# A change to a kernel

A Trainium2 kernel in raw Bass. Each change is traced through the code before it is run; then its result is given, and at the end why.

## The inputs

From the reference program:

~~~python
D_MODEL = 1024
BATCH = 1
SEQ = 512
DEPTH = 1
DEC_BATCH = 1
DEC_SEQ = 512
PAST_LEN = 128
GRID_W = 64
ROPE_THETA = 10000.0
Q_BLOCK = 128
RMS_EPS = 1e-6
GQA_HEADS = 8
GQA_KV_HEADS = 2
GQA_HEAD_DIM = 64
MLA_HEADS = 8
MLA_Q_LORA = 256
MLA_KV_LORA = 128
MLA_NOPE = 64
MLA_ROPE = 32
MLA_V = 64
D_GQA_OUT = GQA_HEADS * GQA_HEAD_DIM
D_MLA_OUT = MLA_HEADS * MLA_V
D_MIX = D_GQA_OUT + D_MLA_OUT
IN_SPLITS = (
    GQA_HEADS * GQA_HEAD_DIM,
    GQA_KV_HEADS * GQA_HEAD_DIM,
    GQA_KV_HEADS * GQA_HEAD_DIM,
    MLA_Q_LORA,
    MLA_KV_LORA,
    MLA_ROPE,
)
D_IN = sum(IN_SPLITS)
N_EXPERTS = 16
CAPACITY_FACTOR = 2
D_FF_EXPERT = 1024
kernel_name = "hybrid_gqa_mla_ec_moe_encoder"
_drawn_inputs = setup_inputs
def setup_inputs(seed: int = 0) -> dict:
    key = jax.random.key(seed)
    ks = jax.random.split(key, 24)
    f32 = jnp.float32
    def nrm(k, shape, fan_in):
        return jax.random.normal(k, shape, f32) * (fan_in ** -0.5)
    def gain(k, n):
        return 1.0 + 0.02 * jax.random.normal(k, (n,), f32)
    return {
        'x_prompt': jax.random.normal(ks[0], (BATCH, SEQ, D_MODEL), f32),
        'x_sample': jax.random.normal(ks[1], (DEC_BATCH, DEC_SEQ, D_MODEL), f32),
        'norm_attn': gain(ks[2], D_MODEL),
        'w_in': nrm(ks[3], (D_MODEL, D_IN), D_MODEL),
        'gqa_q_norm': gain(ks[4], GQA_HEAD_DIM),
        'gqa_k_norm': gain(ks[5], GQA_HEAD_DIM),
        'mla_q_a_norm': gain(ks[6], MLA_Q_LORA),
        'mla_w_uq': nrm(ks[7], (MLA_Q_LORA, MLA_HEADS * (MLA_NOPE + MLA_ROPE)), MLA_Q_LORA),
        'mla_q_nope_norm': gain(ks[8], MLA_NOPE),
        'mla_q_pe_norm': gain(ks[9], MLA_ROPE),
        'mla_kv_a_norm': gain(ks[10], MLA_KV_LORA),
        'mla_w_ukv': nrm(ks[11], (MLA_KV_LORA, MLA_HEADS * (MLA_NOPE + MLA_V)), MLA_KV_LORA),
        'mla_k_nope_norm': gain(ks[12], MLA_NOPE),
        'mla_k_pe_norm': gain(ks[13], MLA_ROPE),
        'out_norm_a': gain(ks[14], D_GQA_OUT),
        'out_norm_b': gain(ks[15], D_MLA_OUT),
        'w_o': nrm(ks[16], (D_MIX, D_MODEL), D_MIX),
        'norm_ffn': gain(ks[17], D_MODEL),
        'w_router': nrm(ks[18], (D_MODEL, N_EXPERTS), D_MODEL),
        'w_gate': nrm(ks[19], (N_EXPERTS, D_MODEL, D_FF_EXPERT), D_MODEL),
        'w_up': nrm(ks[20], (N_EXPERTS, D_MODEL, D_FF_EXPERT), D_MODEL),
        'w_down': nrm(ks[21], (N_EXPERTS, D_FF_EXPERT, D_MODEL), D_FF_EXPERT),
    }
def setup_inputs(seed=0):
    import zlib
    import numpy as np
    out = dict(_drawn_inputs(seed))
    spreads = {}
    factors = {'gqa_q_norm': 4.338,
     'gqa_k_norm': 3.893,
     'mla_q_a_norm': 3.763,
     'mla_q_nope_norm': 4.543,
     'mla_q_pe_norm': 6.606,
     'mla_k_nope_norm': 4.623,
     'mla_k_pe_norm': 7.026,
     'out_norm_a': 4.165,
     'out_norm_b': 4.308,
     'norm_ffn': 4.272}
    for name, (base, spread) in spreads.items():
        noise = np.random.default_rng([zlib.crc32(name.encode()), seed]).standard_normal(out[name].shape)
        drawn = base * np.exp(spread * noise) if base else spread * noise
        out[name] = __import__('jax').numpy.asarray(drawn.astype(out[name].dtype))
    for name, factor in factors.items():
        out[name] = (out[name] * factor).astype(out[name].dtype)
    return out
~~~

## The kernel

This version passes the check below. Parts that the changes do not touch are left out, as marked.

~~~python
from contextlib import ExitStack
import numpy as np
import concourse.bass as bass
from concourse import mybir
F32 = mybir.dt.float32
F32R = mybir.dt.float32r
U32 = mybir.dt.uint32
ALU = mybir.AluOpType
ACT = mybir.ActivationFunctionType
AX = mybir.AxisListType
P = 128
BANK = 512
EPS = 1e-6
SETS, SEQ, D = 2, 512, 1024
GRID_W, ROPE_THETA = 64, 10000.0
TS = SEQ // P
T = SETS * TS
KD = D // P
QH, KVH, HD = 8, 2, 64
MH, Q_LORA, KV_LORA, NOPE, PE_D, VD = 8, 256, 128, 64, 32, 64
# ... lines 21 to 33 left out
EXPERTS, FF = 16, 1024
# ... lines 35 to 38 left out
GU_CHUNKS, DOWN_CHUNKS = 8, 4
CHUNKS = GU_CHUNKS + DOWN_CHUNKS
GATE_UP = ("w_gate", "w_up")
SQUARE, QUARTERS = 32, 4
OUT_RING = 3
G_ATTN, G_QA, G_KVA, G_OUT, G_QN, G_KN, G_FFN, G_KN2, G_ROWS = 0, 8, 10, 11, 19, 20, 21, 29, 30
# ... lines 45 to 62 left out
class Phase:
# ... lines 64 to 67 left out
    def sem(self, name):
        self.sems.append(self.nc.alloc_semaphore(f"{name}_{self.suffix}"))
        return self.sems[-1]
# ... lines 71 to 76 left out
        self.engine, self.sem, self.n = engine, sem, 0
# ... lines 78 to 82 left out
def build(nc, a, out):
# ... lines 84 to 87 left out
    h2_dram = nc.dram_tensor("h2", [T * P, D], F32).ap()
# ... lines 89 to 92 left out
    with ExitStack() as ctx:
        sb = lambda name, shape, dt=F32: ctx.enter_context(nc.sbuf_tensor(name, shape, dt))
        ps = ctx.enter_context(nc.psum_tensor("ps", [P, 8, BANK], F32))
# ... lines 96 to 98 left out
        k["ident"] = sb("ident", [P, P])
# ... lines 100 to 107 left out
        k["gcol"] = sb("gcol", [P, G_ROWS])
# ... lines 109 to 116 left out
        class Map:
            def __init__(self, at):
                self.at = at
            def __call__(self, name, shape, dt=F32):
                free = int(np.prod(shape[1:])) * 4
                t = nc.alloc_sbuf_tensor_at(name, shape, dt, offset=self.at)
                self.at += (free + 63) // 64 * 64
                return t
# ... lines 125 to 130 left out
        rows = Map(arena)
# ... lines 132 to 182 left out
        bm.at = max(bm.at, weights_at + (KD + 4) * D * 4)
# ... lines 184 to 205 left out
        om = Map(weights_at)
        wo = {}
# ... lines 208 to 210 left out
        om = Map(w_in_end)
        wo["lo"] = om("wolo", [P, KD, D], F32R)
# ... lines 213 to 218 stand in the diff
        wo["othi"], wo["otlo"] = [om2("othi0", [P, KD, P], F32R)], [om2("otlo0", [P, KD, P], F32R)]
        wo["sq"] = om2("sqo", [P, D])
        wo["othi"].append(om2("othi1", [P, KD, P], F32R))
        wo["otlo"].append(om2("otlo1", [P, KD, P], F32R))
        wo["x1"] = [om2(f"x1_{i}", [P, D]) for i in range(2)]
# ... lines 224 to 236 stand in the diff
        mm = Map(arena)
        moe = {}
# ... lines 239 to 253 left out
        mm.at = w_in_end
# ... lines 255 to 269 left out
    x, xhi, xlo, chi, clo, sq, ra, small = (tp[n] for n in ("x", "xhi", "xlo", "chi", "clo", "sq", "ra", "small"))
    sqk, sqq, xb, xT = tp["sqk"], tp["sqq"], tp["xb"], tp["xT"]
    TURNED = 3
    heads = QH + KVH
    LAST = T - 1
# ... lines 275 to 284 left out
    sem = phase.sem
# ... lines 286 to 293 left out
    xt_ready, xhi_done, xlo_done = sem("xt_ready"), sem("xhi_done"), sem("xlo_done")
    lat_done, proj_done, row_copied, row_squared = (
        sem(n) for n in ("lat_done", "proj_done", "row_copied", "row_squared"))
# ... lines 297 to 301 left out
    rl_done, ra_done, rk_done, rb_done = sem("rl_done"), sem("ra_done"), sem("rk_done"), sem("rb_done")
# ... lines 303 to 320 left out
        first = NOPE + VD
# ... lines 322 to 419 left out
        at = 0
# ... lines 421 to 737 left out
                dve.scalar_tensor_tensor(out=w["rowlo"][:, i, :], in0=w_raw[:, i, 0:C_CQ], scalar=gain,
                                         in1=w["rowhi"][:, i, :].bitcast(F32), op0=ALU.mult, op1=ALU.subtract).then_inc(wlo_done, 1)
# ... lines 740 to 764 left out
            dve.tensor_scalar(k["gcol"][:, G_QN:G_QN + 1], k["gcol"][:, G_QN:G_QN + 1], float(QK) ** -0.5, None,
                              ALU.mult).then_inc(gcol_ready, 1)
# ... lines 767 to 847 left out
def attend(phase, project_signals, a, k, att, wo, ps, banks, o_dram, r_dram, wo_loaded):
# ... lines 849 to 854 left out
    NU = len(units)
# ... lines 856 to 882 left out
    PAIRS = NU // 2
    pthi, ptlo, ot = (att[n] for n in ("pthi", "ptlo", "ot"))
    sem = phase.sem
# ... lines 886 to 890 left out
    pj_stored, rk_done = project_signals["pj_stored"], project_signals["rk_done"]
    o_stored, r_stored, STORED = pj_stored[:OUT_RING], pj_stored[OUT_RING], 16
    r_loaded, MLA_STORED = project_signals["mla_stored"][2:4], 32
    wo_hi, wo_lo = sem("wo_hi"), sem("wo_lo")
# ... lines 895 to 960 left out
    def gpsimd_program(pool, row_roots, last_squares, query_roots, key_roots, row_norms, rotate_keys_pe, rotate_queries, rotate_keys, mla_parts, group_sums, acc_done):
        LAST = T - 1
# ... lines 963 to 978 left out
        def finish_rows():
# ... lines 980 to 994 left out
            pool.wait_ge(rk_done, T)
            add_halves(1)
            for part in mla_parts(LAST):
                part()
# ... lines 999 to 1007 stand in the diff
                  HEADS + QH: (2, TS * (HEADS - 2), 4), HEADS + QH + 1: (1, TS * (HEADS + QH), 6)}
# ... lines 1009 to 1143 left out
    def scalar_program(act, rows, queries, keys_values, o_high, o_squares, route_rest):
# ... lines 1145 to 1174 left out
        for u in range(NU + STEPS):
# ... lines 1176 to 1183 left out
            if 1 <= u <= NU:
# ... lines 1185 to 1188 left out
                act.activation(att["p"][v % 3][:], ps[:, S_BANKS[v % 3], :], ACT.Exp, bias=att["nmax"][:, v:v + 1],
                               accum_out=att["sum"][:, v:v + 1]).then_inc(exp_done, 1)
            if u == 2:
                keys_values(T - 1)
            if 0 <= u - 3 < NU:
# ... lines 1194 to 1197 left out
                act.activation(pthi[v // 2 % 2][:, :, pair_cols(v)],
                               ps[:, T_BANKS[v % 2], :].rearrange("p (a c) -> p a c", a=TS), ACT.Copy).then_inc(pthi_done, 1)
            if u == NU - 2:
                o_high(0, 0)
            elif u == NU + 1:
                o_high(0, 1)
# ... lines 1204 to 1210 stand in the diff
            dve.wait_ge(prep_hi, n + 1)
            src = ps[:, PREP, :]
            if h < QH and kind == "q":
                dst = qhi[g % 2]
                high, low = (slice(HD, P), slice(0, HD)) if second(kind, g) else (slice(0, HD), slice(HD, P))
                dve.scalar_tensor_tensor(out=dst[low, :], in0=src[high, :], scalar=float(HD) ** -0.5,
                                         in1=dst[high, :].bitcast(F32), op0=ALU.mult, op1=ALU.subtract).then_inc(prep_lo, 1)
# ... lines 1218 to 1222 left out
            elif bare(kind, g):
                part, gain = (slice(NOPE, P), G_KN2) if second(kind, g) else (slice(0, NOPE), G_KN)
                hi, lo = khi[buffer_of[g]], klo[buffer_of[g]]
                dve.scalar_tensor_tensor(out=lo[0:NOPE, :], in0=src[part, :], scalar=k["gcol"][part, gain:gain + 1],
                                         in1=hi[0:NOPE, :].bitcast(F32), op0=ALU.mult, op1=ALU.subtract).then_inc(prep_lo, 1)
# ... lines 1228 to 1230 left out
                dve.scalar_tensor_tensor(out=lo[0:QK, :], in0=src[0:QK, :], scalar=k["gcol"][0:QK, gain:gain + 1],
                                         in1=hi[0:QK, :].bitcast(F32), op0=ALU.mult, op1=ALU.subtract).then_inc(prep_lo, 1)
        LAST = T - 1
        prepare("k", 0)
        prepare("q", 0)
        for u in range(NU + STEPS):
# ... lines 1237 to 1255 left out
            elif u == 6:
                dve.wait_ge(rb_done, LAST)
                query_stats(LAST)
# ... lines 1259 to 1270 stand in the diff
    attend_signals = {"exp_done": exp_done, "ptlo_done": ptlo_done, "ot_copied": ot_copied,
                      "score_ready": score_ready, "prep_lo": prep_lo, "pt_ready": pt_ready, "wo_lo": wo_lo, "preps": len(preps),
# ... lines 1273 to 1275 left out
def load_chunk(sp, a, moe, raw_loaded, slot, name, e, i):
    dst = moe["raw"][slot][:].rearrange("p (k n) -> p k n", k=2)
    if isinstance(e, int) and e == 0 and name in GATE_UP:
        rows = a[name][0].rearrange("(b j k l) n -> l b j k n", b=QUARTERS, j=SQUARE, k=2)
# ... lines 1280 to 1287 left out
def route(phase, a, x_dram, k, wo, moe, ps, banks, o_dram, r_dram, out_rows, h2_rows, raw_loaded, attend_signals):
    exp_done, ptlo_done, ot_copied, score_ready, prep_lo, pt_ready, wo_lo, preps, ones_ready = (
        attend_signals[n] for n in ("exp_done", "ptlo_done", "ot_copied", "score_ready", "prep_lo", "pt_ready", "wo_lo", "preps", "ones_ready"))
    o_stored, STORED = attend_signals["o_stored"], 16
    o_loaded, MLA_STORED = attend_signals["mla_stored"][0:2], 32
    ORDER = [0, 1, 4, 5, 2, 6, 3, 7]
    PAIRS_DONE = [sum(1 for i in range(TS) if ORDER.index(i) <= j and ORDER.index(TS + i) <= j) for j in range(T)]
# ... lines 1295 to 1302 stand in the diff
    ss2, r2 = (lambda j: column(32, j)), (lambda j: column(40, j))
    lmax, lsum, lrec, nbias = (lambda j: column(48, j)), (lambda j: column(56, j)), (lambda j: column(64, j)), (lambda j: column(72, j))
# ... lines 1305 to 1310 stand in the diff
        return aff[t % TS % 2], slice(t // TS * 32, t // TS * 32 + EXPERTS)
    sem = phase.sem
    xr_loaded, W_LOADED = attend_signals["w_loaded"][0:3], 16
# ... lines 1314 to 1331 stand in the diff
        sp.dma_start(xr[j % 3][:], x_dram[t]).then_inc(xr_loaded[j % 3], 16)
# ... lines 1333 to 1335 left out
    def store_scaled(sp, u):
        sp.wait_ge(h2_done, u + 1)
        sp.dma_start(h2_rows[ORDER[u]], h2[u % 2][:]).then_inc(h2_stored[u % 2], 16)
# ... lines 1339 to 1368 left out
    def gpsimd_pieces(pool):
# ... lines 1370 to 1385 left out
        def rest():
            for i in range(2):
                pool.memset(aff[i][:], 0.0).then_inc(aff_cleared, 1)
# ... lines 1389 to 1396 stand in the diff
                u = j - 1
# ... lines 1398 to 1412 left out
    def tensor_pieces(pe):
# ... lines 1414 to 1421 left out
        def product(j, c):
            if c % GROUP_CHUNKS == 0:
                pe.wait_ge(otlo_done, 2 * j + c // GROUP_CHUNKS + 1)
            if j == 0 and c == 0:
                pe.wait_ge(exp_done, UNITS)
                pe.wait_ge(wo_lo, KD)
            elif j == 0 and c == GROUP_CHUNKS:
                pe.wait_ge(ptlo_done, UNITS)
            elif c == 0:
                pe.wait_ge(group_added, 2 * j)
            elif c == GROUP_CHUNKS:
                pe.wait_ge(x1_done, 2 * j)
            group = WO[c // GROUP_CHUNKS]
            for lhs, rhs in ((othi[j % 2], "hi"), (othi[j % 2], "lo"), (otlo[j % 2], "hi")):
                for n in range(2):
                    last = pe.matmul(group[n], lhs[:, c, :], wo[rhs][:, c, n * BANK:(n + 1) * BANK],
                                     start=(c % GROUP_CHUNKS == 0 and rhs == "hi" and lhs is othi[j % 2]),
                                     stop=(c % GROUP_CHUNKS == GROUP_CHUNKS - 1 and lhs is otlo[j % 2]))
            if c % GROUP_CHUNKS == GROUP_CHUNKS - 1:
                last.then_inc(wo_done, 1)
        def last_product(n, chunks):
            dst = WO[1][n]
            for c in chunks:
                if c == GROUP_CHUNKS and n == 0:
                    pe.wait_ge(otlo_done, 2 * LAST + 2)
                    pe.wait_ge(x1_done, 2 * LAST)
                for lhs, rhs in ((othi[LAST % 2], "hi"), (othi[LAST % 2], "lo"), (otlo[LAST % 2], "hi")):
                    last = pe.matmul(dst, lhs[:, c, :], wo[rhs][:, c, n * BANK:(n + 1) * BANK],
                                     start=(c == GROUP_CHUNKS and rhs == "hi" and lhs is othi[LAST % 2]),
                                     stop=(c == KD - 1 and lhs is otlo[LAST % 2]))
            if c == KD - 1:
                last.then_inc(wo_done, 1)
        def x_transposes(j, b):
            pe.wait_ge(x1_done, 2 * j + b + 1)
            if j:
                pe.wait_ge(x1t_copied, 2 * j - 1 + b)
            else:
                pe.wait_ge(ot_copied, ALL)
            for i in range(4):
# ... lines 1461 to 1482 stand in the diff
        def rest():
            for j in range(T):
                for c in range(KD if j < LAST else GROUP_CHUNKS):
# ... lines 1486 to 1492 left out
                    if j + 1 < T and c == KD - 1:
# ... lines 1494 to 1519 stand in the diff
                act.wait_ge(acc_done, j)
            else:
                act.wait_ge(otlo_done, 2)
            act.activation(osq[:], o[j % 2][:], ACT.Square).then_inc(osq_done, 1)
        def x_square(j):
            act.wait_ge(x1_done, 2 * j + 2)
            act.activation(sq[:], x1[j % 2][:], ACT.Square, accum_out=ss2(j)).then_inc(ss2_done, 1)
        def x_copies(j):
# ... lines 1528 to 1534 stand in the diff
            act.wait_ge(x1_done, 2 * LAST + n + 1)
# ... lines 1536 to 1550 stand in the diff
                act.wait_ge(h2_stored[j % 2], 16 * (j // 2))
            act.activation(h2[j % 2][:].rearrange("p (b c j) -> p b c j", b=QUARTERS, j=SQUARE),
                           x1[j % 2][:].rearrange("p (b j c) -> p b c j", b=QUARTERS, j=SQUARE), ACT.Copy, scale=r2(j)).then_inc(h2_scaled, 1)
        def rest():
            act.wait_ge(pt_ready, UNITS)
            for j in range(T):
                if j:
                    x_square(j - 1)
                    x_copies(j - 1)
# ... lines 1560 to 1565 stand in the diff
                    o_high(j + 1, 1)
# ... lines 1567 to 1572 left out
            scale_rows(LAST)
# ... lines 1574 to 1591 stand in the diff
            dve.tensor_scalar(sso(j), SS[:, 2 * j:2 * j + 2], 1.0 / C_K, EPS, ALU.mult, ALU.add).then_inc(sso_done, 1)
        def add_first(j):
# ... lines 1594 to 1596 left out
            for n in range(2):
                cols = slice(n * BANK, (n + 1) * BANK)
                dve.scalar_tensor_tensor(out=xr[j % 3][:, cols], in0=WO[0][n], scalar=ro(j)[:, 0:1],
                                         in1=xr[j % 3][:, cols], op0=ALU.mult, op1=ALU.add).then_inc(group_added, 1)
# ... lines 1601 to 1611 left out
        def add_second(j):
            dve.wait_ge(wo_done, 2 * j + 2)
            if j >= 2:
                dve.wait_ge(x1_stored[j % 2], 16 * (j // 2))
                dve.wait_ge(ss2_done, j - 1)
                dve.wait_ge(x1t_ready, 2 * (j - 1))
# ... lines 1618 to 1620 left out
            for n in range(2):
                cols = slice(n * BANK, (n + 1) * BANK)
                dve.wait_ge(group_added, 2 * j + n + 1)
# ... lines 1624 to 1637 stand in the diff
        def copy_pair(j):
            i = ORDER[j] % TS
            dve.wait_ge(at_ready, i + 1)
            dve.tensor_copy(k["affT"][:, i * P:(i + 1) * P], AT).then_inc(at_done, 1)
            dve.wait_ge(at_done, i + 1)
        def list_of(part, r):
            return k["gates"][:, part, 8 * r:8 * r + 8], k["idx8"][:, part, 8 * r:8 * r + 8]
        def largest(part, tokens, r, rows=None):
            values, _ = list_of(part, r)
            steps.did(dve.max(values, k["affT"][:, tokens] if rows is None else rows))
        def find(part, tokens, r, rows=None):
# ... lines 1649 to 1652 left out
        def top_eight(part, tokens, r, rows=None):
# ... lines 1654 to 1657 left out
            if r < CAP // 8 - 1:
                steps.did(dve.match_replace(left, values, left if rows is None else rows, -1.0))
# ... lines 1660 to 1666 stand in the diff
            place, step = k["places"][:, 0, :], k["places"][:, 1, :]
# ... lines 1668 to 1677 left out
        def rest():
            EARLY, LATE = slice(0, SEQ - P), slice(SEQ - P, SEQ)
# ... lines 1680 to 1687 stand in the diff
                    logit_bias(j - 1)
                    affinities(j - 1)
                add_first(j)
                if j and closes(j - 1):
# ... lines 1692 to 1699 stand in the diff
            affinities(LAST - 2)
# ... lines 1701 to 1714 left out
            top_eight(0, EARLY, 6)
# ... lines 1716 to 1730 stand in the diff
    raw, hi, lo = moe["raw"], moe["hi"], moe["lo"]
    xe, xehi, xelo, silu, h, hthi, htlo, y = (moe[n] for n in ("xe", "xehi", "xelo", "silu", "h", "hthi", "htlo", "y"))
    X, G, U, Y = (0, 1), (2, 3), (4, 5), (6, 7)
    LAST = EXPERTS - 1
# ... lines 1735 to 1737 left out
    merged, x1_stored, h2_stored, h2_done, rows_set = (
# ... lines 1739 to 1741 left out
    xt, idx4 = moe["xt"], moe["idx4"]
    PART = D // QUARTERS
    GATHERED = 16 * QUARTERS
# ... lines 1745 to 1752 left out
    def loads_of(e, j):
        parts = P // SQUARE
# ... lines 1755 to 1757 left out
    sem = phase.sem
    hi_done, lo_done, chunk_used = sem("hi_done"), sem("lo_done"), sem("chunk_used")
    route_ready, gates_ready, idx_ready = sem("route_ready"), sem("gates_ready"), sem("idx_ready")
    xe_loaded, xt_ready, xehi_done, xelo_done = sem("xe_loaded"), sem("xe_transposed"), sem("xehi_done"), sem("xelo_done")
# ... lines 1762 to 1768 stand in the diff
        need_split = sp.alloc_register("need_split")
        def load(e, j, name, of, i):
            sp.reg_mov(need_split, at(e, j) - RING + 1)
            sp.wait_ge(raw_loaded[0], 16)
# ... lines 1773 to 1778 stand in the diff
        with sp.Fori(2, EXPERTS) as e:
            for j in range(GU_CHUNKS):
# ... lines 1781 to 1786 left out
    def gpsimd_program(pool):
# ... lines 1788 to 1797 left out
        def add_rows(e):
            pool.tensor_copy(moe["give"][:], moe["idxT"][:, bass.ds(e, 1)]).then_inc(y_free, 1)
            pool.reg_mov(need_free, e + 1)
            pool.reg_mov(need_output, 2 * e + 2)
            pool.wait_ge(idx_ready, 2)
            pool.wait_ge(y_free, need_free)
            pool.wait_ge(y_done, need_output)
            pool.indirect_dma_start(out, bass.IndirectOffsetOnAxis(moe["give"][:, 0:1], 0), y[:, :], None,
                                    compute_op=ALU.add).then_inc(added, 16)
# ... lines 1807 to 1818 stand in the diff
        with pool.Fori(2, LAST) as e:
            pool.wait_ge(xt_ready, e + 2)
# ... lines 1821 to 1826 stand in the diff
            pool.wait_ge(y_done, 2 * LAST + n + 1)
            pool.indirect_dma_start(out_halves, bass.IndirectOffsetOnAxis(moe["give2"][:, n:n + 1], 0),
                                    y[:, n * BANK:(n + 1) * BANK], None, compute_op=ALU.add).then_inc(added_half, 16)
    def tensor_program(pe):
# ... lines 1831 to 1835 left out
        def gate_up(e, i):
# ... lines 1837 to 1843 stand in the diff
                pe.wait_ge(xelo_done, 2 * e + i // 2 + 1)
            for m, dst in enumerate((Y if first else G, U)):
                j = 2 * i + m
                w = slot_of(e, j)
# ... lines 1848 to 1855 stand in the diff
                        pe.matmul(ps[:, dst[n], :], rowhi[:, c, :], lo[w][:, cols], start=False, stop=False)
                        last = pe.matmul(ps[:, dst[n], :], rowlo[:, c, :], hi[w][:, cols], start=False, stop=c == KD - 1)
# ... lines 1858 to 1905 left out
        pe.transpose(ps[0:CAP, Y[0], 0:PAIRED], k["best"][:], k["ident"][0:PAIRED, 0:PAIRED]).then_inc(route_ready, 1)
        pe.wait_ge(merged, 2)
        for n in range(2):
            last = pe.transpose(ps[:, U[0], 64 * n:64 * n + PAIRED], k["token4"][:, n].rearrange("p b i -> p (b i)"),
                                k["ident"][0:PAIRED, 0:PAIRED])
# ... lines 1911 to 1925 stand in the diff
        for i in range(4):
# ... lines 1927 to 1931 left out
    def scalar_program(act):
# ... lines 1933 to 1978 left out
        pair = lambda c: ps[:, X[0] if c else G[1], c * P:(c + 2) * P].rearrange("p (a c) -> p a c", a=2)
        act.wait_ge(ahead_turned, 1)
        act.activation(hthi[:, 0:2, :], pair(0), ACT.Copy).then_inc(ahead_high, 1)
        act.wait_ge(xt_ready, 1)
        act.activation(hthi[:, 2:4, :], pair(2), ACT.Copy).then_inc(xehi_done, 1)
# ... lines 1984 to 1986 left out
        for j in range(1, GU_CHUNKS):
            c = j + AHEAD
            if c < GU_CHUNKS:
# ... lines 1990 to 1996 stand in the diff
        with act.Fori(1, LAST) as e:
# ... lines 1998 to 2001 left out
        for n in range(2):
            act.wait_ge(y_half, n + 1)
            act.activation(y[:, n * BANK:(n + 1) * BANK], ps[:, G[n], :], ACT.Copy,
                           scale=moe["gT"][:, LAST:LAST + 1]).then_inc(y_done, 1)
    def vector_program(dve):
# ... lines 2007 to 2010 left out
        def low(dst, part, b, ready, n, done):
            dve.wait_ge(ready, n)
            cols = slice(4 * b, 4 * b + 4)
            dve.tensor_tensor(dst[:, cols, :], ps[:, X[b], :].rearrange("p (a c) -> p a c", a=4),
                              part[:, cols, :].bitcast(F32), ALU.subtract).then_inc(done, 1)
        def rows_low(e, b):
            dve.wait_ge(xehi_done, 2 * e + 1 + b)
            cols = slice(4 * b, 4 * b + 4)
# ... lines 2019 to 2025 stand in the diff
                cols = slice(n * BANK, (n + 1) * BANK)
                dve.wait_ge(silu_done, 2 * e + n + 1)
                dve.tensor_tensor(h[:, cols], ps[:, U[n], :], silu[:, cols], ALU.mult).then_inc(h_done, 1)
# ... lines 2029 to 2050 left out
            dve.tensor_scalar(moe["idxT"][slots, :], columns, float(n * SEQ), None, ALU.add).then_inc(idx_ready, 1)
# ... lines 2052 to 2066 left out
        for j in range(1, RING):
            if j == RING - 1:
                dve.wait_ge(x1_stored[0], 16 * T // 2)
            if j == 3:
                for c in (0, 2):
                    dve.wait_ge(xehi_done if c else ahead_high, 1)
                    dve.tensor_tensor(htlo[:, c:c + 2, :], ps[:, X[0] if c else G[1], c * P:(c + 2) * P].rearrange("p (a c) -> p a c", a=2),
                                      hthi[:, c:c + 2, :].bitcast(F32), ALU.subtract).then_inc(xelo_done if c else ahead_low, 1)
                low(htlo, hthi, 1, xehi_done, 2, xelo_done)
# ... lines 2076 to 2091 stand in the diff
        low(htlo, hthi, 1, hthi_done, 2 * LAST + 2, htlo_done)
# ... lines 2093 to 2145 left out
~~~

## The check

Each version is built for the chip and then run in the instruction-level simulator with its race detector on. The run must end, and the outputs must be finite and agree with the reference within bounds. A version can fail by a data race, a semaphore race, a deadlock, NaN or inf, wrong values, a read of memory that it has not written, or a refusal by the build. The simulator fills memory that was never written with NaN and refuses most reads of bytes that still belong to an earlier tile.

## Change 1, to the kernel above

~~~diff
--- before.py
+++ after.py
@@ -213,6 +213,9 @@
         wo["small"] = om("smallo", [P, 128])
         wo["wr"] = om("wr", [P, KD, EXPERTS])
         wo["aff"] = [om(f"aff{i}", [P, 64]) for i in range(2)]
+        wo["wrwide"] = om("wrwide", [P, KD, 32])
+        wo["parts"] = om("parts", [P, P])
+        wo["picks"] = om("picks", [P, EXPERTS])
         assert om.at <= end
         om3 = Map(temps_at)
         wo["o"], wo["x"] = [om2("o0", [P, KD, P])], [om2("xr0", [P, D])]
@@ -224,13 +227,10 @@
         wo["h2T"] = om2("h2T", [P, KD, P])
         assert om2.at <= w_in_end
         wo["o"].append(om3("o1", [P, KD, P]))
-        wo["x"].append(om3("xr1", [P, D]))
-        next_gained = om3("gained1", [P, KD, P])
-        wo["x"].append(om3("xr2", [P, D]))
+        wo["x"] += [om3("xr1", [P, D]), om3("xr2", [P, D])]
         assert om3.at <= sq_at
         wo["h2"] = [om3(f"h2_{i}", [P, D]) for i in range(2)]
         wo["gffn"] = om3("gffn", [P, D])
-        wo["gained"] = [Map(om3.at)("gained0", [P, KD, P]), next_gained]
         wo["osq"] = om3("osq", [P, KD, P])
         wo["acc"] = om3("acc", [P, 2, P])
         assert om3.at <= weights_at, (om3.at - weights_at)
@@ -999,9 +999,11 @@
         def split_output_weights(pool, i):
             raw = wo["raw"][:, i % 4, :]
             pool.wait_ge(wo_loaded, 16 * (2 if i < 4 else i // 2 + 1))
-            pool.tensor_copy(wo["hi"][:, i, :], raw).then_inc(wo_hi, 1)
+            gain = k["gcol"][:, G_OUT + i:G_OUT + i + 1]
+            pool.tensor_scalar(wo["hi"][:, i, :], raw, gain, None, ALU.mult).then_inc(wo_hi, 1)
             pool.wait_ge(wo_hi, i + 1)
-            pool.tensor_tensor(wo["lo"][:, i, :], raw, wo["hi"][:, i, :].bitcast(F32), ALU.subtract).then_inc(wo_lo, 1)
+            pool.scalar_tensor_tensor(out=wo["lo"][:, i, :], in0=raw, scalar=gain, in1=wo["hi"][:, i, :].bitcast(F32),
+                                      op0=ALU.mult, op1=ALU.subtract).then_inc(wo_lo, 1)
         split_at = {HEADS + 2: 0, HEADS + 3: 1, HEADS + 4: 2, HEADS + 6: 3, HEADS + 7: 4, HEADS + QH + 1: 5,
                     HEADS + QH + 2: 6, HEADS + QH + 4: 7}
         copies = {QH: (2, 0, 0), QH + 1: (1, TS * QH, 2),
@@ -1204,7 +1206,7 @@
             elif u == NU + 3:
                 o_squares(0)
         route_rest()
-    def vector_program(dve, row_stats, query_stats, key_stats, rb_done, rk_done, apply_gain, o_low, route_rest):
+    def vector_program(dve, row_stats, query_stats, key_stats, rb_done, rk_done, o_low, route_rest):
         def prepare(kind, g):
             n = prep_index[kind, g]
             h = g % HEADS
@@ -1259,12 +1261,8 @@
             elif u == 10:
                 dve.wait_ge(rk_done, LAST)
                 key_stats(LAST)
-            if u == NU - 3:
-                apply_gain(0, 0)
-            elif u == NU - 1:
+            if u == NU - 1:
                 o_low(0, 0)
-            elif u == NU:
-                apply_gain(0, 1)
             elif u == NU + 2:
                 o_low(0, 1)
         route_rest()
@@ -1295,8 +1293,9 @@
     closes = lambda j: PAIRS_DONE[j] > (PAIRS_DONE[j - 1] if j else 0)
     UNITS, ALL = SETS * HEADS * TS, SETS * HEADS
     LAST = T - 1
-    o, gained, xr, h2, gffn, sq, wr, small, aff = (wo[n] for n in ("o", "gained", "x", "h2", "gffn", "sq", "wr", "small", "aff"))
+    o, xr, h2, gffn, sq, wr, small, aff = (wo[n] for n in ("o", "x", "h2", "gffn", "sq", "wr", "small", "aff"))
     osq, acc = wo["osq"], wo["acc"]
+    wrwide, parts, picks = wo["wrwide"], wo["parts"], wo["picks"]
     othi, otlo, x1, xT = (wo[n] for n in ("othi", "otlo", "x1", "h2T"))
     column = lambda at, j, n=1: small[:, at + n * j:at + n * j + n]
     sso, ro = (lambda j: column(0, j, 2)), (lambda j: column(16, j, 2))
@@ -1305,6 +1304,8 @@
     last_sums = small[:, 80:82]
     SS, XT, LG, AT = ps[:, 0, :], (5, 6), ps[:, 7, 0:EXPERTS], ps[0:PAIRED, 7, P:2 * P]
     WO = [[ps[:, 1, :], ps[:, 2, :]], [ps[:, 3, :], ps[:, 4, :]]]
+    PARTS, GROUPS = ps[:, 7, 2 * P:3 * P], 4
+    parts_made, made = (lambda j: 2 * j + 1), (lambda j: 2 * j + (2 if j < LAST else 1))
     GROUP_CHUNKS = C_K // P
     def aff_of(j):
         t = ORDER[j]
@@ -1314,18 +1315,18 @@
     small_loaded, wr_scaled, aff_cleared = sem("small_loaded"), sem("wr_scaled"), sem("aff_cleared")
     x1_stored, h2_stored = [sem("x1_stored0"), sem("x1_stored1")], [sem("h2_stored0"), sem("h2_stored1")]
     sso_done, ro_done, group_added = sem("sso_done"), sem("ro_done"), sem("group_added")
-    o_ready, othi_done, otlo_done = sem("o_gained"), sem("othi_done"), sem("otlo_done")
+    othi_done, otlo_done = sem("othi_done"), sem("otlo_done")
     osq_done, acc_done, ss_ready = sem("osq_done"), sem("acc_done"), sem("ss_ready")
     wo_done, x1_done, ss2_done, r2_done = sem("wo_done"), sem("x1_done"), sem("ss2_done"), sem("r2_done")
     h2_scaled, h2_done = sem("h2_scaled"), sem("h2_done")
-    x1t_ready, x1t_copied, x1t_half, lg_ready = sem("x1t_ready"), sem("x1t_copied"), sem("x1t_half"), sem("lg_ready")
-    lmax_done, nbias_done, lexp_done, lrec_done, aff_done = sem("lmax_done"), sem("nbias_done"), sem("lexp_done"), sem("lrec_done"), sem("aff_done")
+    x1t_ready, x1t_copied, x1t_half, logits_made = sem("x1t_ready"), sem("x1t_copied"), sem("x1t_half"), sem("logits_made")
+    lmax_done, nbias_done, logits_read, lrec_done, aff_done = sem("lmax_done"), sem("nbias_done"), sem("logits_read"), sem("lrec_done"), sem("aff_done")
     at_ready, at_done, merged, psteps, vsteps = sem("at_ready"), sem("at_done"), sem("merged"), sem("pool_steps_r"), sem("vector_steps_r")
     def load_rows(sp, j):
         t = ORDER[j]
         if j >= 2:
             sp.wait_ge(osq_done, j - 1)
-            sp.wait_ge(o_ready, 2 * (j - 1))
+            sp.wait_ge(otlo_done, 2 * (j - 1))
         sp.dma_start(o[j % 2][:], o_dram[t]).then_inc(o_loaded[j % 2], 16)
         if j >= 3:
             sp.wait_ge(x1_done, 2 * (j - 2))
@@ -1389,8 +1390,14 @@
             group_root(0)
             group_sums(1)
             pool.wait_ge(small_loaded, 32)
-            pool.tensor_tensor(wr[:], wr[:], k["gcol"][:, G_FFN:G_FFN + KD].unsqueeze(2).to_broadcast([P, KD, EXPERTS]),
+            pool.memset(wrwide[:, :, EXPERTS:32], 0.0).then_inc(wr_scaled, 1)
+            pool.tensor_tensor(wrwide[:, :, 0:EXPERTS], wr[:], k["gcol"][:, G_FFN:G_FFN + KD].unsqueeze(2).to_broadcast([P, KD, EXPERTS]),
                                ALU.mult).then_inc(wr_scaled, 1)
+            for a in range(GROUPS):
+                rows = slice(32 * a, 32 * a + 32)
+                pool.wait_ge(wr_scaled, 2 + a)
+                pool.tensor_copy(picks[rows, :], k["ident"][rows, 32 * a:32 * a + EXPERTS]).then_inc(wr_scaled, 1)
+            pool.wait_ge(wr_scaled, 2 + GROUPS)
             for j in range(1, T + 1):
                 if j < T:
                     group_root(j)
@@ -1461,22 +1468,33 @@
                 c = 4 * b + i
                 last = pe.transpose(ps[:, XT[b], i * P:(i + 1) * P], x1[j % 2][:, c * P:(c + 1) * P], k["ident"][:])
             last.then_inc(x1t_ready, 1)
-        def logits(j):
+        def logit_parts(j):
             if j:
-                pe.wait_ge(lexp_done, j)
+                pe.wait_ge(logits_read, made(j - 1))
                 if PAIRS_DONE[j - 1]:
                     pe.wait_ge(at_done, PAIRS_DONE[j - 1])
             else:
-                pe.wait_ge(wr_scaled, 1)
+                pe.wait_ge(wr_scaled, 2 + GROUPS)
             for c in range(KD):
-                if j == LAST and c == 0:
+                if c % GROUPS == 0:
+                    pe.wait_ge(x1t_copied, 2 * j + c // GROUPS + 1)
+                group = 32 * (c % GROUPS)
+                last = pe.matmul(PARTS[group:group + 32, :], wrwide[:, c, :], xT[:, c, :], start=c < GROUPS, stop=c >= GROUPS)
+            last.then_inc(logits_made, 1)
+        def logit_sums(j):
+            pe.wait_ge(logits_read, parts_made(j))
+            pe.matmul(LG, parts[:], picks[:], start=True, stop=True).then_inc(logits_made, 1)
+        def last_logits():
+            pe.wait_ge(logits_read, made(LAST - 1))
+            if PAIRS_DONE[LAST - 1]:
+                pe.wait_ge(at_done, PAIRS_DONE[LAST - 1])
+            for c in range(KD):
+                if c == 0:
                     pe.wait_ge(x1t_half, 1)
-                elif j == LAST and c == 4:
+                elif c == 4:
                     pe.wait_ge(x1t_copied, 2 * LAST + 1)
-                elif c % 4 == 0:
-                    pe.wait_ge(x1t_copied, 2 * j + c // 4 + 1)
-                last = pe.matmul(LG, xT[:, c, :], wr[:, c, :], start=(c == 0), stop=(c == KD - 1))
-            last.then_inc(lg_ready, 1)
+                last = pe.matmul(LG, xT[:, c, :], wrwide[:, c, 0:EXPERTS], start=(c == 0), stop=(c == KD - 1))
+            last.then_inc(logits_made, 1)
         def pair_transposes(j):
             pe.wait_ge(aff_done, j + 1)
             pe.transpose(AT, aff_of(j)[0][:, 0:PAIRED], k["ident"][:]).then_inc(at_ready, 1)
@@ -1494,26 +1512,30 @@
                         group_squares(j + 1)
                     at = 2 if j == LAST - 1 else 3
                     if j and c == at:
-                        logits(j - 1)
-                    if j and c == at + 1 and closes(j - 1):
+                        logit_parts(j - 1)
+                    if j and c == at + 1:
+                        logit_sums(j - 1)
+                    if j and c == (at + 2 if j == LAST - 1 else at + 3) and closes(j - 1):
                         pair_transposes(j - 1)
-            last_product(0, range(GROUP_CHUNKS, KD))
+            last_product(0, range(GROUP_CHUNKS, GROUP_CHUNKS + 1))
+            logit_sums(LAST - 1)
+            last_product(0, range(GROUP_CHUNKS + 1, KD))
             last_product(1, range(GROUP_CHUNKS, KD - 1))
             x_transposes(LAST, 0)
             last_product(1, range(KD - 1, KD))
             for _ in range(6):
                 pe.transpose(SS[:, P:2 * P], k["ident"][:], k["ident"][:])
             x_transposes(LAST, 1)
-            logits(LAST)
+            last_logits()
             pair_transposes(LAST)
         return product, rest
     def scalar_pieces(act):
         def o_high(j, b):
-            act.wait_ge(o_ready, 2 * j + b + 1)
+            act.wait_ge(o_loaded[j % 2], MLA_STORED + 16 * (j // 2 + 1))
             if j >= 2 and b == 0:
                 act.wait_ge(wo_done, 2 * (j - 1))
             cols = slice(4 * b, 4 * b + 4)
-            act.activation(othi[j % 2][:, cols, :], gained[min(j, 1)][:, cols, :], ACT.Copy).then_inc(othi_done, 1)
+            act.activation(othi[j % 2][:, cols, :], o[j % 2][:, cols, :], ACT.Copy).then_inc(othi_done, 1)
         def o_squares(j):
             act.wait_ge(o_loaded[j % 2], MLA_STORED + 16 * (j // 2 + 1))
             if j:
@@ -1528,7 +1550,7 @@
             for b in range(2):
                 act.wait_ge(x1t_ready, 2 * j + b + 1)
                 if j and b == 0:
-                    act.wait_ge(lg_ready, j)
+                    act.wait_ge(logits_made, parts_made(j - 1))
                 act.activation(xT[:, 4 * b:4 * b + 4, :], ps[:, XT[b], :].rearrange("p (a c) -> p a c", a=4), ACT.Copy).then_inc(x1t_copied, 1)
         def square_half(n):
             cols = slice(n * BANK, (n + 1) * BANK)
@@ -1536,15 +1558,20 @@
             act.activation(sq[:, cols], x1[LAST % 2][:, cols], ACT.Square, accum_out=last_sums[:, n:n + 1]).then_inc(ss2_done, 1)
         def copy_last_transposed():
             act.wait_ge(x1t_ready, 2 * LAST + 1)
-            act.wait_ge(lg_ready, LAST)
+            act.wait_ge(logits_made, parts_made(LAST - 1))
             act.activation(xT[:, 0:4, :], ps[:, XT[0], :].rearrange("p (a c) -> p a c", a=4), ACT.Copy).then_inc(x1t_half, 1)
+        def copy_parts(j):
+            act.wait_ge(logits_made, parts_made(j))
+            if j:
+                act.wait_ge(logits_made, made(j - 1))
+            act.activation(parts[:], PARTS, ACT.Copy).then_inc(logits_read, 1)
         def exponentials(j):
             pair, cols = aff_of(j)
             act.wait_ge(nbias_done, j + 1)
             act.wait_ge(aff_cleared, 2)
             if ORDER[j] % TS >= 2:
                 act.wait_ge(at_ready, ORDER[j] % TS - 1)
-            act.activation(pair[:, cols], LG, ACT.Exp, bias=nbias(j), scale=r2(j), accum_out=lsum(j)).then_inc(lexp_done, 1)
+            act.activation(pair[:, cols], LG, ACT.Exp, bias=nbias(j), scale=r2(j), accum_out=lsum(j)).then_inc(logits_read, 1)
         def scale_rows(j):
             act.wait_ge(r2_done, j + 1)
             if j >= 2:
@@ -1560,6 +1587,7 @@
                 if j + 1 < T:
                     o_high(j + 1, 0)
                 if j:
+                    copy_parts(j - 1)
                     exponentials(j - 1)
                 if j + 1 < T:
                     o_squares(j + 1)
@@ -1574,18 +1602,10 @@
         return o_high, o_squares, rest
     def vector_pieces(dve):
         steps = Steps(dve, vsteps)
-        def apply_gain(j, b):
-            cols = slice(4 * b, 4 * b + 4)
-            if b == 0:
-                dve.wait_ge(o_loaded[j % 2], MLA_STORED + 16 * (j // 2 + 1))
-                if j >= 2:
-                    dve.wait_ge(otlo_done, 2 * j)
-            dve.tensor_tensor(gained[min(j, 1)][:, cols, :], o[j % 2][:, cols, :],
-                              k["gcol"][:, G_OUT + 4 * b:G_OUT + 4 * b + 4].unsqueeze(2).to_broadcast([P, 4, P]), ALU.mult).then_inc(o_ready, 1)
         def o_low(j, b):
             cols = slice(4 * b, 4 * b + 4)
             dve.wait_ge(othi_done, 2 * j + b + 1)
-            dve.tensor_tensor(otlo[j % 2][:, cols, :], gained[min(j, 1)][:, cols, :], othi[j % 2][:, cols, :].bitcast(F32),
+            dve.tensor_tensor(otlo[j % 2][:, cols, :], o[j % 2][:, cols, :], othi[j % 2][:, cols, :].bitcast(F32),
                               ALU.subtract).then_inc(otlo_done, 1)
         def group_means(j):
             dve.wait_ge(ss_ready, j + 1)
@@ -1624,14 +1644,14 @@
                 dve.scalar_tensor_tensor(out=x1[j % 2][:, cols], in0=WO[1][n], scalar=ro(j)[:, 1:2],
                                          in1=xr[j % 3][:, cols], op0=ALU.mult, op1=ALU.add).then_inc(x1_done, 1)
         def logit_bias(j):
-            dve.wait_ge(lg_ready, j + 1)
+            dve.wait_ge(logits_made, made(j))
             dve.tensor_reduce(lmax(j), LG, AX.X, ALU.max, negate=True).then_inc(lmax_done, 1)
             dve.wait_ge(lmax_done, j + 1)
             dve.wait_ge(r2_done, j + 1)
             dve.tensor_tensor(nbias(j), lmax(j), r2(j), ALU.mult).then_inc(nbias_done, 1)
         def affinities(j):
             pair, cols = aff_of(j)
-            dve.wait_ge(lexp_done, j + 1)
+            dve.wait_ge(logits_read, made(j))
             dve.reciprocal(lrec(j), lsum(j)).then_inc(lrec_done, 1)
             dve.wait_ge(lrec_done, j + 1)
             dve.tensor_tensor(pair[:, cols], pair[:, cols], lrec(j).to_broadcast([P, EXPERTS]), ALU.mult).then_inc(aff_done, 1)
@@ -1660,7 +1680,7 @@
                 steps.wait()
         def copy_last_transposed():
             dve.wait_ge(x1t_ready, 2 * LAST + 2)
-            dve.wait_ge(lg_ready, LAST)
+            dve.wait_ge(logits_made, parts_made(LAST - 1))
             dve.tensor_copy(xT[:, 4:KD, :], ps[:, XT[1], :].rearrange("p (a c) -> p a c", a=4)).then_inc(x1t_copied, 1)
         def merge():
             first, second = k["gates"][:, 0, :], k["gates"][:, 1, CAP - 1::-1]
@@ -1680,8 +1700,6 @@
             for j in range(LAST - 1):
                 if j:
                     add_second(j - 1)
-                apply_gain(j + 1, 0)
-                apply_gain(j + 1, 1)
                 group_means(j)
                 o_low(j + 1, 0)
                 if j:
@@ -1692,8 +1710,6 @@
                     copy_pair(j - 1)
                 o_low(j + 1, 1)
             add_second(LAST - 2)
-            apply_gain(LAST, 0)
-            apply_gain(LAST, 1)
             group_means(LAST - 1)
             o_low(LAST, 0)
             logit_bias(LAST - 2)
@@ -1716,15 +1732,15 @@
             largest(0, EARLY, 7)
             add_last(1)
             find(0, EARLY, 7)
+            copy_last_transposed()
             steps.did(dve.tensor_copy(k["places"][:, 0, :], k["idx8"][:, 0, :]))
-            copy_last_transposed()
             logit_bias(LAST)
             affinities(LAST)
             dve.wait_ge(at_ready, TS)
             for r in range(CAP // 8):
                 top_eight(1, LATE, r, None if r else AT)
             merge()
-        return apply_gain, o_low, rest
+        return o_low, rest
     route_signals = {"merged": merged, "x1_stored": x1_stored, "h2_stored": h2_stored, "h2_done": h2_done}
     return ((sync_first, sync_second, sync_program), gpsimd_pieces, tensor_pieces, scalar_pieces, vector_pieces), route_signals
 def experts(phase, a, k, moe, ps, banks, out, h2_dram, raw_loaded, route_signals):
@@ -1762,7 +1778,7 @@
     silu_done, h_done = sem("silu_done"), sem("h_done")
     ht_ready, hthi_done, htlo_done = sem("h_transposed"), sem("hthi_done"), sem("htlo_done")
     y_half, y_done, y_free, added, added_half = sem("y_half"), sem("y_done"), sem("y_free"), sem("added"), sem("added_half")
-    give2_ready = sem("give2_ready")
+    give2_ready, rows0_loaded = sem("give2_ready"), sem("rows0_loaded")
     ahead_turned, ahead_high, ahead_low = sem("ahead_turned"), sem("ahead_high"), sem("ahead_low")
     psteps = sem("pool_steps_e")
     def sync_program(sp):
@@ -1773,6 +1789,8 @@
             sp.wait_ge(lo_done, need_split)
             load_chunk(sp, a, moe, raw_loaded, raw_of(e, j), name, of, i)
         for j in range(CHUNKS):
+            if j == 0:
+                sp.wait_ge(rows0_loaded, 16)
             sp.wait_ge(lo_done, j + 1 if j < RING else at(1, j) - RING + 1)
             name, of, i = (GATE_UP[j % 2], 1, j // 2) if j < GU_CHUNKS else ("w_down", 0, j - GU_CHUNKS)
             load_chunk(sp, a, moe, raw_loaded, raw_of(1, j), name, of, i)
@@ -1807,12 +1825,11 @@
             pool.wait_ge(added, 16 * e + 16)
         pool.wait_ge(hi_done, 1)
         pool.tensor_tensor(lo[0][:], raw[0][:], hi[0][:].bitcast(F32), ALU.subtract).then_inc(lo_done, 1)
+        pool.wait_ge(idx_ready, 2)
         for i in range(2):
+            pool.wait_ge(h2_stored[i], 16 * T // 2)
             pool.wait_ge(x1_stored[i], 16 * T // 2)
-            pool.wait_ge(h2_stored[i], 16 * T // 2)
-        pool.wait_ge(idx_ready, 2)
-        pool.indirect_dma_start(xe[:, :], None, h2_dram, bass.IndirectOffsetOnAxis(moe["idxT"][:, 0:1], 0)).then_inc(xe_loaded, 16)
-        pool.wait_ge(xt_ready, 2)
+        pool.indirect_dma_start(xt[:, :], None, h2_dram, bass.IndirectOffsetOnAxis(moe["idxT"][:, 0:1], 0)).then_inc(rows0_loaded, 16)
         gather(1)
         pool.wait_ge(xt_ready, 3)
         gather(2)
@@ -1821,6 +1838,7 @@
             gather(e + 1)
             add_rows(e - 2)
         add_rows(LAST - 2)
+        pool.drain()
         add_rows(LAST - 1)
         pool.wait_ge(give2_ready, 4)
         for n in range(2):
@@ -1837,7 +1855,7 @@
             first = isinstance(e, int) and e == 0
             rowhi, rowlo = (hthi, htlo) if first else (xehi, xelo)
             if first and i == 0:
-                pe.wait_ge(ahead_low, 1)
+                pe.wait_ge(ahead_high, 1)
             elif first and i == 1:
                 pe.wait_ge(xelo_done, 1)
             elif i % 2 == 0:
@@ -1848,8 +1866,18 @@
                 if j == 1 and not first:
                     pe.wait_ge(h_done, 2 * e)
                 pe.wait_ge(lo_done, at(e, j) + 1)
+                if first and j == 0:
+                    for n in range(2):
+                        cols = slice(n * BANK, (n + 1) * BANK)
+                        pe.matmul(ps[:, dst[n], :], rowhi[:, 0, :], hi[w][:, cols], start=True, stop=False)
+                        pe.matmul(ps[:, dst[n], :], rowhi[:, 0, :], lo[w][:, cols], start=False, stop=False)
+                    pe.wait_ge(ahead_low, 1)
+                    for n in range(2):
+                        pe.matmul(ps[:, dst[n], :], rowlo[:, 0, :], hi[w][:, n * BANK:(n + 1) * BANK], start=False, stop=False)
                 for kk in range(2):
                     c = 2 * i + kk
+                    if first and j == 0 and c == 0:
+                        continue
                     for n in range(2):
                         cols = slice(kk * D + n * BANK, kk * D + (n + 1) * BANK)
                         pe.matmul(ps[:, dst[n], :], rowhi[:, c, :], hi[w][:, cols], start=c == 0, stop=False)
@@ -1911,15 +1939,15 @@
         last.then_inc(route_ready, 1)
         for _ in range(24):
             pe.transpose(ps[:, G[0], 0:P], k["ident"][:], k["ident"][:])
-        pe.wait_ge(xe_loaded, 16)
+        pe.wait_ge(rows0_loaded, 16)
         for i in range(4):
             bank = G[1] if i < 2 else X[0]
-            last = pe.transpose(ps[:, bank, i * P:(i + 1) * P], xe[:, i * P:(i + 1) * P], k["ident"][:])
+            last = pe.transpose(ps[:, bank, i * P:(i + 1) * P], xt[:, i * P:(i + 1) * P], k["ident"][:])
             if i == 1:
                 last.then_inc(ahead_turned, 1)
         last.then_inc(xt_ready, 1)
         for i in range(4):
-            last = pe.transpose(ps[:, X[1], i * P:(i + 1) * P], xe[:, BANK + i * P:BANK + (i + 1) * P], k["ident"][:])
+            last = pe.transpose(ps[:, X[1], i * P:(i + 1) * P], xt[:, BANK + i * P:BANK + (i + 1) * P], k["ident"][:])
         last.then_inc(xt_ready, 1)
         pe.wait_ge(give2_ready, 4)
         pe.wait_ge(idx_ready, SETS + QUARTERS)
@@ -1990,7 +2018,7 @@
                 split(0, c)
             else:
                 split(1, c - GU_CHUNKS)
-            if j == GU_CHUNKS - 2:
+            if j == GU_CHUNKS - 4:
                 for b in range(2):
                     rows_high(1, b)
         gate(0)
@@ -2019,7 +2047,7 @@
             dve.tensor_tensor(by_quarter(xelo[:, cols, :]), turned_rows[:, cols], by_quarter(xehi[:, cols, :].bitcast(F32)),
                               ALU.subtract).then_inc(xelo_done, 1)
         def turn_rows(e):
-            dve.wait_ge(xe_loaded, GATHERED * e + 16)
+            dve.wait_ge(xe_loaded, GATHERED * e)
             dve.transpose(xt[:], xe[:]).then_inc(xt_ready, 1)
         def product(e):
             for n in range(2):
@@ -2076,16 +2104,17 @@
             split(0, j)
         for j in range(1, GU_CHUNKS):
             c = j + AHEAD
+            if j == GU_CHUNKS - 1:
+                product(0)
             if c < GU_CHUNKS:
                 split(0, c)
             else:
                 split(1, c - GU_CHUNKS)
-            if j == GU_CHUNKS - 2:
+            if j == GU_CHUNKS - 4:
                 for b in range(2):
                     rows_low(1, b)
-            elif j == GU_CHUNKS - 3:
+            elif j == GU_CHUNKS - 5:
                 turn_rows(1)
-        product(0)
         with dve.Fori(1, LAST) as e:
             turn(e, True)
         turn(LAST, False)
~~~

### Trace

1. Hunks in order.
- Memory: `wrwide` (1024 B per partition), `parts` (512 B) and `picks` (64 B) join `om`; `gained` goes, so `h2`, `gffn`, `osq` and `acc` move 4096 B down.
- `split_output_weights`: gain `G_OUT+i` folds into `wo["hi"]` and `wo["lo"]`.
- `vector_program`, `vector_pieces`: `apply_gain` and `o_ready` go; `o_high` and `o_low` read `o`.
- `load_rows` waits on `otlo_done`.
- Pool `rest`: builds `wrwide` and `picks`; `wr_scaled` counts to 6.
- Logits: four column groups into `PARTS` (bank 7, columns 256:384), ACT copy to `parts`, then a pick matmul to `LG`; `logits_made` and `logits_read`.
- DVE tail: `copy_last_transposed` before the `places` copy.
- Experts: first gather goes to `xt` with `rows0_loaded`; `xe_loaded` shifts by 16; SP wait; `pool.drain()`; chunk 0 split in `gate_up`; `rows_high`, `rows_low`, `turn_rows` and `product(0)` come earlier.

2. Is the folded gain the same mathematics? The old `gained[:, c]` was `o[:, c]` times `gcol[:, G_OUT + c]`, per partition. `wo["hi"][:, i, :]` holds chunk i with the contraction index on partitions, and `gain` is `k["gcol"][:, G_OUT + i:G_OUT + i + 1]`, so each product term is equal. The low part is `raw*gain - hi`, the residue of the rounded high part. `o_squares` still reads ungained `o`, as before. Equal values.

3. Are the new Pool operands legal? All are SBUF; the scalar is [P,1] fp32. The Trainium skill does not say that Pool refuses `scalar_tensor_tensor`, and it does not show that Pool takes it; this remains a risk. The writer of the `G_OUT` columns is in left-out lines, as is the wait that orders it before Pool.

4. Who protects `o`, `othi` and `otlo` now that `apply_gain` and its waits are gone? `o_high(j,0)` waits `o_loaded[j % 2]` at 32+16*(j//2+1): 48 for j=0 and 1, 64 for j=2. `o_low` waits `othi_done`, which follows that load. For reuse, `load_rows(2)` waits `osq_done` 1 and `otlo_done` 2, that is `o_squares(0)` and both `o_low(0,·)`; `o_high(0)` precedes those. `load_rows(7)` waits 6 and 12, through row 5. `othi` reuse: `wo_done >= 2*(j-1)` means products through j-2. `otlo` follows by `othi_done`. All three buffers are covered.

5. Does the pick matmul give the logits? `PARTS[32a:32a+32]` sums chunks a and a+4: `start=c < GROUPS`, `stop=c >= GROUPS`. By the Trainium skill's PSUM page, a start clears bits over bank × written quadrants, and the four groups sit in four quadrants, so none clears another. `picks[32a+i, e]` is the identity's entry, one for i equal to e; rows 16 to 31 give zero, and `wrwide[:, :, 16:32]` was zeroed. So `LG = parts.T @ picks` is [token, expert]. Every byte of `picks` is written over the four copies, and `logit_parts(0)` waits `wr_scaled` 2+4=6, all increments.

6. Counts. PE adds one to `logits_made` per part and per sum: j=0 gives 1, 2; j=3 gives 7, 8; j=6 gives 13, 14; `last_logits` gives 15 = `made(7)`. ACT's `logits_read` follows the same numbers: `copy_parts(j)` 2j+1, `exponentials(j)` 2j+2, and `exponentials(7)` 15. Each counter has one incrementing engine.

7. Can bank 7 collide? `logit_parts(j)` waits `logits_read >= made(j-1)`, so the `LG` readers (DVE through `nbias_done`, then ACT) are done, and `at_done >= PAIRS_DONE[j-1]` covers the `AT` copy. `logit_sums(j)` waits for `copy_parts(j)`. `pair_transposes` waits `aff_done`, which follows the exponentials. `copy_parts(j+1)` comes after `logit_parts(j+1)`, thus after the pair copy. Nothing overlaps there.

8. `xT` and `parts` reuse: `x_copies(j)` waits `parts_made(j-1)`, after which PE no longer reads `xT`. `parts` is rewritten only after `made(j-1)`. Both last copies wait 13 and write after `logit_parts(6)`.

9. Deadlock in the PE loop? PAIRS_DONE is 0,0,1,2,2,3,3,4, so closings fall at j=2, 3, 5, 7. Middle trip j=3: parts(2) at c=3, sums(2) at c=4, the pair at c=6; j=6 uses c=2, 3, 4. At j=7 c stops at 3: parts(6) at 3, then the added `logit_sums(LAST - 1)` follows one chunk; closes(6) is false. `product(j,4)` needs `x1_done` 2j and `otlo_done` 2j+2; in DVE's printed loop both precede `logit_bias(j-1)`. For j=7, DVE's order stands in left-out lines. `copy_parts(6)` needs only parts(6) and ACT's earlier pieces, none of which visibly needs the last product.

10. `last_product(0, range(4, 5))` ends with c=4 and adds nothing; `range(5, 8)` ends at c=7 and increments. Start stays on c=4 only; the sum between goes to another bank. Sound.

11. Memory moves. `gffn` and `osq` now lie 4096 B lower; the load's guard against older temporaries is in left-out lines. `h2_0` takes bytes that earlier held `xr2`, itself loaded below `sq_at`. `om` grows by 1600 B against `assert om.at <= end`; the total cannot be formed.

12. The first gather into `xt`: are its bytes free? It waits `idx_ready` 2 (after the merge, hence after the last logits) and all `h2_stored` and `x1_stored`; route's tile reads lie before these. `turn_rows(1)` overwrites `xt` only after DVE's `low(htlo, hthi, 1, xehi_done, 2, ...)`, whose `xehi_done` 2 implies the second `xt_ready`, so PE has read it. `xe` has no e=0 reader, which justifies dropping `xt_ready` 2. `GATHERED * e` is 64 after `gather(1)`.

13. `gate_up` chunk 0: `hthi[:, 0:2]` is complete at `ahead_high` 1; `htlo` is read after `ahead_low`; c=1 follows. Does dropping the early `ahead_low` expose bank 6, which held the `best` transpose? PE still waits `idx_ready` 6 and `give2_ready` 4; the bank's reader is in left-out lines, but DVE's index work comes after the first `route_ready`. Terms are the same six per chunk pair, with one start per bank.

14. DVE's `product(0)` before its last split needs `silu_done` from `gate(0)`, after ACT's last split. That split is the high part; its raw chunk needs `lo_done` 5, already given. SP's `rows0_loaded` wait depends on Pool, whose stores SP issued earlier in route. No cycle shows. `turn_rows(1)` at j=3 precedes `rows_low(1)` at j=4.

15. Weighing: no certain fault was found. Ranked risks: H over the Pool `scalar_tensor_tensor`, then B over the moved `gffn` or the `gcol` order. The riskiest new access is the gather into `xt`, closed by `pool.wait_ge(idx_ready, 2)` with the store waits. The forecast is a pass.

Verdict before the run: it passes the check (chance of passing: 73 in 100).

### Result

The version was refused by the build.

~~~text
ValueError: I-1140: Engine Pool is invalid for TensorScalarPtr instruction. Must be DVE. A scalar_tensor_tensor runs only on the Vector engine (DVE), and the compiler refuses the program. Use nc.vector.scalar_tensor_tensor
  line 2138, in project_and_attend: @block.gpsimd
  line 2141, in _: attend_programs[1](pool, *project_programs[1](pool), group_sums, acc_done)
  line 1041, in gpsimd_program: split_output_weights(pool, split_at[g])
  line 1005, in split_output_weights: pool.scalar_tensor_tensor(out=wo["lo"][:, i, :], in0=raw, scalar=gain, in1=wo["hi"][:, i, :].bitcast(F32),
~~~

## Trying a fix

The message refuses the `pool.scalar_tensor_tensor` of line 1005: that operation runs only on the Vector engine. Step 3 named it as a risk and left it open. Line 1041 calls `split_output_weights` from the Pool program, where the change replaced the subtract by this fused form. The `tensor_scalar` above it had already been issued and was not the line refused. Pool still has to supply `raw*gain - hi`. Scaling `raw` in place by `gain`, copying it to `hi` and subtracting needs only two-operand forms and no extra tile. Each step reads the one before, so `wo_hi` has to count two per chunk: `2 * i + 1` after the scaling, `2 * i + 2` after the copy. Moving the subtract to the Vector engine would need new cross-engine waits. Every other printed `scalar_tensor_tensor` is issued by `dve`.

~~~diff
--- before.py
+++ after.py
@@ -1001,8 +1001,9 @@
             pool.wait_ge(wo_loaded, 16 * (2 if i < 4 else i // 2 + 1))
             gain = k["gcol"][:, G_OUT + i:G_OUT + i + 1]
-            pool.tensor_scalar(wo["hi"][:, i, :], raw, gain, None, ALU.mult).then_inc(wo_hi, 1)
-            pool.wait_ge(wo_hi, i + 1)
-            pool.scalar_tensor_tensor(out=wo["lo"][:, i, :], in0=raw, scalar=gain, in1=wo["hi"][:, i, :].bitcast(F32),
-                                      op0=ALU.mult, op1=ALU.subtract).then_inc(wo_lo, 1)
+            pool.tensor_scalar(raw, raw, gain, None, ALU.mult).then_inc(wo_hi, 1)
+            pool.wait_ge(wo_hi, 2 * i + 1)
+            pool.tensor_copy(wo["hi"][:, i, :], raw).then_inc(wo_hi, 1)
+            pool.wait_ge(wo_hi, 2 * i + 2)
+            pool.tensor_tensor(wo["lo"][:, i, :], raw, wo["hi"][:, i, :].bitcast(F32), ALU.subtract).then_inc(wo_lo, 1)
         split_at = {HEADS + 2: 0, HEADS + 3: 1, HEADS + 4: 2, HEADS + 6: 3, HEADS + 7: 4, HEADS + QH + 1: 5,
                     HEADS + QH + 2: 6, HEADS + QH + 4: 7}
~~~

The refused form is gone; the copy and subtract are those of the passing kernel, now on gained rows, and `wo_lo` still counts one per chunk. No memory is added. The in-place write is safe if the left-out reload of `raw` waits for `wo_lo`, as the old subtract likely required. A left-out wait on `wo_hi` would now count wrongly, which seems unlikely. The larger risk is a fault elsewhere in this wide change that the build refusal hid. Chance of passing: 73 in 100.

The patched version failed with a data race.

~~~text
RaceCondition: Single-core race (core 0)
WRITE(osq_140) without proper synchronization with prior op READ(r1_113) which is Pool instruction #300, but this WRITE is only synchronized with Pool instructions through #295.
Prior Instruction I-1356 :  PL TensorTensor wait:S[mla_stored3_p]>=256 out=[dt.float32@pj_55_set+896:[[4736, 128], [1184, 4], [1, 128]]] in=[dt.float32@pj_55_set+896:[[4736, 128], [1184, 4], [1, 128]], dt.float32@r1_113_set:[[512, 128], [1, 4], [4, 128]]] op=AluOpType.mult  update:S[o_scaled_p]++1
Current Instruction I-7227 : ACT Activation wait:S[otlo_done_p]>=2 out=[dt.float32@osq_140_set:[[1024, 128], [1, 1024]]] in=[dt.float32@o0_124_set:[[1024, 128], [1, 1024]], 0, 1, 0] func=ActivationFunctionType.Square  update:S[osq_done_p]++1
~~~

### A second try, on top of the first

The run built and reached the race detector, so the refusal of the first message is cured; a fault that it hid now shows, which step 11 left open. The Activation write is `o_squares(0)`, waiting for `otlo_done` 2 and filling `osq`. It meets the read of `r1` by Pool instruction #300, while it is ordered only after #295. Nothing printed ties it to #300. In the passing kernel `om3` placed `gained1`, KD*P*4 = 4096 bytes per partition, between `xr1` and `xr2`, and `osq` took the bytes of `gained0`. The change dropped `gained1`, so `xr2`, `h2`, `gffn`, `osq` and `acc` slid down 4096 bytes, and `osq` onto `r1`. A repair has to keep `osq` off `r1`. Leaving the 4096 bytes free puts all the moved tiles back.

~~~diff
--- before.py
+++ after.py
@@ -228,5 +228,7 @@
         assert om2.at <= w_in_end
         wo["o"].append(om3("o1", [P, KD, P]))
-        wo["x"] += [om3("xr1", [P, D]), om3("xr2", [P, D])]
+        wo["x"].append(om3("xr1", [P, D]))
+        om3.at += KD * P * 4
+        wo["x"].append(om3("xr2", [P, D]))
         assert om3.at <= sq_at
         wo["h2"] = [om3(f"h2_{i}", [P, D]) for i in range(2)]
~~~

Every `om3` tile regains its address in the passing kernel, so both `om3` asserts hold as they did. The wait for `otlo_done` 2 now follows `o_low(0, 1)`, later in the Vector program than the old write of `gained0`, so `osq` inherits at least that order. `load_rows` likewise waits for later counts than before. What stays open is `wrwide`, `parts` and `picks` over older bytes, and the changed expert order, neither reached for certain by the run. Chance of passing: 72 in 100.

The patched version passed the check.

The run confirms the two patches together, in the simulator and not on a chip; no run tested the 4096-byte gap alone. Both faults are cured. The patch gives up the 4096 bytes that the change had freed, and the fused low part for one more Pool operation per chunk. The placement of `r1` stands in left-out lines, so that the gap keeps `osq` off it is read from the message and the passing run. Whether another moved tile also met a race was not tested. The first try guessed at the reload's wait. The last forecast's "later counts" is wrong: `load_rows` keeps `2 * (j - 1)`, now counted on a later event.

## Why change 1 failed

The rule that decides the refusal comes from the build: a `scalar_tensor_tensor` belongs to the Vector engine. Before the change Pool formed the low part with a plain subtract.

The second fault has its own rule: a tile placed by offset needs its first write ordered after the last use of whatever held those bytes. The slide put `osq` on the bytes of `gffn`. Their old occupant had therefore been covered by the `gffn` load, whose guard is in left-out lines, and not by `osq`'s own waits.

On a chip. The build refuses this version, so no program exists and nothing reaches a chip.

The trace in hindsight. Step 3 met the deciding line and left it open; step 15 ranked that risk first and still forecast a pass. The printed kernel gave the hint: every printed `scalar_tensor_tensor` before the change is issued as `dve.scalar_tensor_tensor`, while Pool's printed compute calls are `tensor_copy`, `tensor_tensor` and `memset`. The Vector page of the Trainium skill also names `scalar_tensor_tensor` among the instructions it discusses.

Step 11 had the second fault within reach. It noted that `gffn` and `osq` lie 4096 bytes lower and then asked only about "the load's guard". `osq` is not loaded: the Activation engine writes it in `o_squares`, and for row 0 the printed waits are those on `o_loaded` and on `otlo_done` 2. Neither names Pool's last work on the older temporaries. The step's reading of `h2_0` holds, and the patched version restores the old addresses.

To carry over. When a change gives an engine an instruction that it did not issue before, check that this very instruction is allowed on that engine; a `scalar_tensor_tensor` on Pool is refused at build, and an operation that the kernel issues only from `dve` deserves that doubt. When a tile is dropped from an offset map, added to it or moved in it, check for every tile that gets new bytes who used those bytes last and which wait orders its first write after that use.
